# A change to a kernel

A Trainium2 kernel in raw Bass. Each change is traced through the code before it is run; then its result is given, and at the end why.

## The inputs

From the reference program:

~~~python
D_MODEL = 1024
BATCH = 1
SEQ = 256
DEPTH = 1
N_MOD = 6
EPS = 1e-6
GM_CHUNK = 128
GM_HEAD = 128
GM_GROUPS = D_MODEL // GM_HEAD
GM_WIDTH = GM_GROUPS * GM_HEAD
SSM_INNER = 2 * D_MODEL
SSM_HEAD_DIM = 64
SSM_HEADS = SSM_INNER // SSM_HEAD_DIM
SSM_GROUPS = 8
SSM_STATE = 128
SSM_CONV = 4
SSM_CHUNK = 128
CONV_DIM = SSM_INNER + 2 * SSM_GROUPS * SSM_STATE
D_FF = 4 * D_MODEL
IN_SIZES = (GM_WIDTH, GM_WIDTH, SSM_INNER, CONV_DIM, SSM_HEADS, D_MODEL, D_MODEL)
IN_WIDTH = sum(IN_SIZES)
DEPTH_2 = 2
N_MIXERS = 3
D_FF_2 = 2816
LN_EPS = 1e-5
DEEPNORM_ALPHA = (2 * DEPTH_2) ** 0.25
DEEPNORM_BETA = (8 * DEPTH_2) ** -0.25
A_HEADS = 8
A_HEAD_DIM = D_MODEL // A_HEADS
MOBA_BLOCK = 256
MOBA_TOPK = 3
MOBA_Q_CHUNK = 32
REL_BUCKETS = 32
REL_MAX_EXACT = REL_BUCKETS // 2
REL_MAX_DIST = 128
POOL_WINDOWS = (2, 4, 8, 16)
POOL_GROUP = D_MODEL // len(POOL_WINDOWS)
C_HEADS = 4
C_HEAD_DIM = D_MODEL // C_HEADS
C_CONV = 4
C_CHUNK = 64
_drawn_inputs = setup_inputs
def setup_inputs(seed=0):
    out = dict(first_inputs(seed))
    for name, value in second_inputs(seed + 1).items():
        if name != "x":
            out[name + "_2"] = value
    return out
def setup_inputs(seed=0):
    import zlib
    import numpy as np
    out = dict(_drawn_inputs(seed))
    spreads = {}
    factors = {'b_mod': 3.4,
     'gm_norm_w': 22.004,
     'gm_bs': 4.761,
     'conv_b': 8.0,
     'd_skip': 6.682,
     'ssm_norm_w': 6.571,
     'rel_bias_2': 4.799}
    for name, (base, spread) in spreads.items():
        noise = np.random.default_rng([zlib.crc32(name.encode()), seed]).standard_normal(out[name].shape)
        drawn = base * np.exp(spread * noise) if base else spread * noise
        out[name] = jnp.asarray(drawn.astype(out[name].dtype))
    for name, factor in factors.items():
        out[name] = (out[name] * factor).astype(out[name].dtype)
    return out
~~~

## The kernel

This version passes the check below. Parts that the changes do not touch are left out, as marked.

~~~python
import concourse.bass as bass
from concourse import mybir
from contextlib import ExitStack
F32 = mybir.dt.float32
F32R = mybir.dt.float32r
ACT = mybir.ActivationFunctionType
ALU = mybir.AluOpType
AX = mybir.AxisListType
P = 128
T = 256
TT = T // P
D = 1024
KD = D // P
# ... lines 14 to 25 left out
HP = 64
# ... lines 27 to 54 left out
PLAN = (
# ... lines 56 to 68 left out
DENSE = [panel for panel in PLAN if panel[0] != "mod"]
MODS = len(PLAN) - len(DENSE)
# ... lines 71 to 91 left out
    return mixed + sum(s[2] for s in STAGES[:stage] if s[3] in COUNTED[sem])
FIRST_PANEL = [sum(map(panels_of, STAGES[:n])) for n in range(len(STAGES) + 1)]
FIRST_GROUP = [sum(s[2] for s in STAGES[:n] if s[3] != "tokens") for n in range(len(STAGES) + 1)]
PANELS = FIRST_PANEL[-1]
AT = {panel: n for n, panel in enumerate(DENSE)}
MOD_ORDER = [j for name, j, p in PLAN if name == "mod" and p == 0]
def previous_groups():
    holder, before_it = {}, {}
    for stage, g, p in DENSE:
        if p == 0:
            for h, bank in enumerate(PLAN_BANKS[stage, g]):
                before_it[stage, g, h] = holder.get(bank)
            for h, bank in enumerate(PLAN_BANKS[stage, g]):
                holder[bank] = (stage, g, h)
    return before_it
BANK_BEFORE = previous_groups()
GROUP_ORDER = {}
for _stage, _g, _p in DENSE:
    if _p == 0:
        GROUP_ORDER.setdefault(_stage, []).append(_g)
DENSE_ORDER = [(_stage, _g) for _stage, _g, _p in DENSE if _p == (3 if _stage == "branch_ssm" else 1)]
def taken_count(stage, g, h):
    return 2 * GROUP_ORDER[stage].index(g) + h + 1
PAIRS = 2 * SSM_GROUPS
FILL = AT["gate_a", 0, 0]
def fill_halves(n):
    first = 3 * (n // 2) + (2 if n % 2 else 0)
    return [(FILL + k // 2, k % 2) for k in range(first, first + (1 if n % 2 else 2))]
HEADS_TURNED = {2: (0,), 3: (1,), 4: (2,), 5: (3,), 6: (4,), 7: (5,), 8: (6,), 9: (7,)}
HEADS_SCORED = {0: (0, 1), 2: (2,), 3: (3,), 4: (4,), 5: (5,), 6: (6,), 7: (7,)}
HEADS_SUMMED = {4: (0,), 5: (1,), 6: (2,), 7: (3,), 9: (4,), 10: (5,), 11: (6, 7)}
COLS, _at = {}, 0
for _name, _n in (("b_mod", 48), ("gm_norm", 8), ("conv_b", 32), ("conv_w", 32 * CONV), ("ssm_norm", 16),
                  ("final", 8), ("ln_g", 48), ("ln_b", 48), ("pool_scale", 8), ("d_skip", 16)):
    COLS[_name] = _at
    _at += _n
NCOLS = _at
def two_blocks(nc, panels, x_in, c_in, cols_in, heads_in, ws_in, bs_in, wdt_in, rel_in, onehot_in, inv_in,
               skew, out):
    ctx = ExitStack()
    with ctx:
        def sb(name, shape, dt=F32, stack=ctx):
            return stack.enter_context(nc.sbuf_tensor(name, shape, dt))
        raw = sb("raw", [P, RAW, PANEL])
        w_hi = sb("w_hi", [P, SPLIT, PANEL], F32R)
        w_lo = sb("w_lo", [P, SPLIT, PANEL], F32R)
        ev = sb("ev", [P, 2, BANKS, T])
        XS = sb("XS", [P, KD, 2, T])
        st = sb("st", [P, 4, T])
        part = sb("part", [P, 2, T])
        ident = sb("ident", [P, P])
        ident_r = sb("ident_r", [P, P], F32R)
        never = sb("never", [P, P], F32R)
        ones = sb("ones", [P, P])
        mean_w = sb("mean_w", [P, P])
        gmean_w = sb("gmean_w", [P, P])
        cols = sb("cols", [P, NCOLS])
        tiny = sb("tiny", [P, 2])
        mod = sb("mod", [P, 48])
        phase = ExitStack()
        H = sb("H", [P, KD, 2, T], F32R, phase)
        rev_stack = ExitStack()
        rev = sb("rev", [P, HEADS, BIAS_COLS], F32, rev_stack)
        rev_stack.close()
# ... lines 156 to 161 stand in the diff
        v_nat = sb("v_nat", [P, KD, TT, P], F32, sgu)
        sgu.close()
        gm_stack = ExitStack()
        YA = sb("YA", [P, KD, 2, T], F32R, gm_stack)
        gm_stack.close()
        MX = sb("MX", [P, KD, 2, T], F32R, phase)
        early = ExitStack()
        onehot_r = sb("onehot_r", [33, BIAS_COLS], F32R, early)
        rel_r = sb("rel_r", [33, 2, HEADS], F32R, early)
        sb("over_xbc0", [P, 4 * T - BIAS_COLS - 2 * HEADS], F32, early)
        c_f = sb("c_f", [P, KD], F32, early)
        rel = sb("rel", [33, HEADS], F32, early)
        onehot = sb("onehot", [33, BIAS_COLS], F32, early)
        wdt = sb("wdt", [P, KD, 32], F32, early)
        sb("over_xbc1", [P, 4 * T - KD - HEADS - BIAS_COLS - 32 * KD], F32, early)
        mod_row = sb("mod_row", [P, 4 * CHUNK], F32, early)
# ... lines 178 to 184 stand in the diff
        heads = sb("heads", [P, 2, 32], F32, phase)
        c_r = sb("c_r", [P, KD, COPY], F32, phase)
        cb = sb("cb", [P, 2, 3 * P], F32, phase)
        wdt_r = sb("wdt_r", [P, KD, 2, 32], F32R, phase)
        dtv = sb("dtv", [P, 5, TT, 32], F32, phase)
        ea = sb("ea", [P, 32], F32, phase)
        cum_r = sb("cum_r", [64, T], F32R, phase)
        pick_r = sb("pick_r", [64, 32], F32R, phase)
        phase.close()
        yb_stack = ExitStack()
        YB = sb("YB", [P, 16, 2, T], F32R, yb_stack)
        yb_stack.close()
        second = ExitStack()
        sb("H_again", [P, KD, 2, T], F32, second)
        near = sb("near", [P, HEADS, T], F32, second)
        mlp = ExitStack()
        HH = sb("HH", [P, 32, 2, T], F32R, mlp)
        mlp.close()
        attn = ExitStack()
        qk = sb("qk", [P, 16, T], F32, attn)
        AO = sb("AO", [P, KD, 2, T], F32R, attn)
        v_tok = sb("v_tok", [P, TT, D], F32, attn)
        probs = sb("probs", [P, 4, 3 * P], F32, attn)
        probs_t = sb("probs_t", [P, 4, 3 * P], F32, attn)
        sm = sb("sm", [P, HEADS, 8], F32, attn)
        attn.close()
        pooling = ExitStack()
        PG = sb("PG", [P, KD, 2, T], F32R, pooling)
        pu = sb("pu", [P, KD, PAD + T], F32, pooling)
        pw = sb("pw", [P, 20, PAD + T], F32, pooling)
        pooled = sb("pooled", [P, KD, T], F32, pooling)
        pooling.close()
        inv_stack = ExitStack()
        sb("inv_skip", [P, 32, 2, T], F32, inv_stack)
        inv = sb("inv", [P, 4, 16], F32, inv_stack)
        inv_stack.close()
        second.close()
        banks = ctx.enter_context(nc.psum_tensor("banks", [P, 2 * BANKS, CHUNK], F32))
        def sem(name):
            return ctx.enter_context(nc.semaphore(name))
        loaded = [sem(f"panel_loaded_{r}") for r in range(RAW)]
        panel_hi, panel_lo, half_used = sem("panel_hi"), sem("panel_lo"), sem("half_used")
        taken, activated = sem("banks_taken"), sem("activated")
        operand_hi, operand_lo = sem("operand_hi"), sem("operand_lo")
        first_bank_done = sem("first_bank_done")
        half_taken = {name: sem(f"{name}_taken") for name in GROUP_ORDER}
        bank_done, bank_x = sem("bank_done"), sem("bank_x")
        act_step = sem("act_step")
        vec_step = sem("vec_step")
        S = {n: sem(n) for n in (
            "x_loaded params_loaded c_loaded late_loaded consts_ready c_silu c_zero "
            "v_folded x_folded rel_hi rel_split v_log mod_used mod_summed mod_rowed mod_turned mod_taken ws_loaded dt_got silu_done mix_sum "
# ... lines 237 to 243 stand in the diff
            "conv_first conv_tap tiny_set v_copied s_done s_biased s_max p_exp p_norm "
            "pt_done pt_copied o_done o_hi o_lo "
            "pool_hi pool_lo pool_f pads_clear pool_y_hi pool_y_lo inv_loaded x_stored").split()}
        block = ctx.enter_context(nc.Block())
        xb = XS[:, :, 0, :]
        sq = XS[:, :, 1, :]
        ev8 = ev[:, :, :, :].rearrange("p a b t -> p (a b) t")
        def mod_bank(j):
            k = MOD_ORDER.index(j)
            return MOD_AT[k % 2 if k < 4 else 0]
        def decay(n):
            flat = ev[:, :, :, :].rearrange("p a b t -> p (a b t)")
            return flat[:, n % 2 * 6 * P:(n % 2 + 1) * 6 * P]
        def mod_rows(j):
            k = MOD_ORDER.index(j)
            if k == len(MOD_ORDER) - 1:
                return part[:, :, :].rearrange("p a t -> p (a t)")
            return mod_row[:, k % 4 * CHUNK:k % 4 * CHUNK + CHUNK]
        def xdt(g, t):
            return XS[:, 4 + 2 * (g % 2) + t, 1, :]
        def stat_bank(stage):
            if stage in ("x", "v"):
                return {"x": 4, "v": 7}[stage]
            return BANKS * ((FIRST_GROUP[INDEX[stage] + 1] - 1) % 2)
        att_group = FIRST_GROUP[INDEX["att_out"]] % 2
        NEAR, FAR = BANKS * att_group, BANKS * (1 - att_group)
        def value_bank(g, t):
            return (NEAR, FAR + 2)[g] + t
        def score_bank(h):
            return FAR + h % 2
        def head_bank(h):
            return NEAR + (2 if h == HEADS - 1 else 3)
        def att_half(i):
            return FIRST_PANEL[INDEX["vals"]] + i // 2, i % 2
        POOLED = FIRST_PANEL[INDEX["pool_group"]]
        def pool_bank(n, b):
            return BANKS * ((FIRST_GROUP[INDEX["pool_group"]] + n) % 2) + b
        def by_group(t):
            return t.rearrange("p (g b) t -> p g b t", b=BANKS)
        def need(eng, s, value):
            if not (isinstance(value, int) and value <= 0):
                eng.wait_ge(s, value)
        def groups(eng, s, body):
            n = STAGES[s][2]
            if n >= 4:
                with eng.Fori(0, n // 2) as turn:
                    body(2 * turn, 0, turn)
                    body(2 * turn + 1, 1, turn)
                if n % 2:
                    body(n - 1, 0, None)
            else:
                for g in range(n):
                    body(g, g % 2, None)
        def by_bank(s, g):
            return STAGES[s][0] in NORMED and isinstance(g, int) and g == STAGES[s][2] - 1
        def bank_count(s, b):
            return (BANKS - 1) * NORMED.index(STAGES[s][0]) + b + 1
        def split_slot(s, u, p):
            return (FIRST_PANEL[s] + 2 * u + p) % SPLIT
        def raw_turn(q):
            return (q + MODS) // RAW
        def ahead(s, g, u, turn, p):
            q = FIRST_PANEL[s] + 2 * g + p + SPLIT
            place = FIRST_PANEL[s] + 2 * u + p + SPLIT
# ... lines 308 to 311 left out
        def raw_place(q):
            whole = PLAN.index(DENSE[q]) if q < len(DENSE) else q + MODS
            return whole % RAW, q % SPLIT, whole // RAW
# ... lines 315 to 335 left out
                return
            for q in range(FIRST_PANEL[s], FIRST_PANEL[s + 1]):
                a = q + SPLIT
                last = q == FIRST_PANEL[s + 1] - 1
                alone = last and STAGES[s][0] in NORMED
                if a < PANELS and not alone:
                    split(a, a % RAW, a % SPLIT, raw_turn(a), halves=(0,) if last else (0, 1))
                for g in range(n):
                    if through(s, g) == q + 1:
                        take_up(s, g, (FIRST_GROUP[s] + g) % 2)
                if a < PANELS and last and not alone:
                    split(a, a % RAW, a % SPLIT, raw_turn(a), halves=(1,))
        def split_after(split, stage_name, half):
            q = FIRST_PANEL[INDEX[stage_name] + 1] - 1 + SPLIT
            if q < PANELS:
                split(q, *raw_place(q), halves=(half,))
        @block.sync
        def _(sp):
            sp.dma_start(c_f[:, :], c_in).then_inc(S["c_loaded"], 16)
            sp.dma_start(rel[0:32, :], rel_in).then_inc(S["rel_loaded"], 16)
            sp.dma_start(onehot[:, :], onehot_in).then_inc(S["rel_loaded"], 16)
            sp.dma_start(cols[:, :], cols_in).then_inc(S["params_loaded"], 16)
            sp.dma_start(xb, x_in).then_inc(S["x_loaded"], 16)
            for r in range(RAW):
                sp.dma_start(raw[:, r, :], panels[r]).then_inc(loaded[r], 16)
            for q in range(RAW, len(PLAN) + RAW):
                name, g, p = PLAN[q - RAW]
                if name == "mod" and MOD_ORDER.index(g) < ROWS:
                    sp.wait_ge(S["mod_used"], 2 * MOD_ORDER.index(g) + p + 1)
                elif name == "mod":
                    sp.wait_ge(S["mod_summed"], 2 * (MOD_ORDER.index(g) - ROWS) + p + 1)
                else:
                    sp.wait_ge(panel_lo, 2 * (AT[name, g, p] + 1))
                sp.dma_start(raw[:, q % RAW, :], panels[q]).then_inc(loaded[q % RAW], 16)
            def refill(n, r):
                sp.wait_ge(panel_lo, 2 * (RAW * n + r - RAW - MODS + 1))
                sp.dma_start(raw[:, r, :], panels[RAW * n + r]).then_inc(loaded[r], 16)
            whole = PANELS + MODS
            with sp.Fori(len(PLAN) // RAW + 1, whole // RAW) as n:
                for r in range(RAW):
                    refill(n, r)
            for q in range(whole // RAW * RAW, whole):
                refill(q // RAW, q % RAW)
            for g in range(4):
                sp.wait_ge(S["norm_x"], KD * 5 + 2 * (g + 1))
                two = slice(2 * g, 2 * g + 2)
                sp.dma_start(out[:, two, :], xb[:, two, :]).then_inc(S["x_stored"], 16)
            sp.wait_ge(S["x_stored"], 64)
        @block.gpsimd
        def _(pool):
            pool.memset(c_r[:, :, :], 0.0).then_inc(S["c_zero"], 1)
            pool.memset(ident[:, :], 0.0).then_inc(S["consts_ready"], 1)
            pool.memset(ones[:, :], 1.0).then_inc(S["consts_ready"], 1)
            pool.memset(mean_w[:, :], 1.0 / D).then_inc(S["consts_ready"], 1)
            pool.memset(gmean_w[:, :], 1.0 / T).then_inc(S["consts_ready"], 1)
            pool.memset(tri[:, :], 1.0).then_inc(S["consts_ready"], 1)
            pool.wait_ge(S["consts_ready"], 5)
            pool.affine_select(out=ident[:, :], in_=ident[:, :], compare_op=ALU.not_equal, fill=1.0,
                               base=0, pattern=[[-1, P]], channel_multiplier=1).then_inc(S["consts_ready"], 1)
            pool.affine_select(out=tri[:, :], in_=tri[:, :], compare_op=ALU.is_ge, fill=0.0,
                               base=0, pattern=[[1, P]], channel_multiplier=-1).then_inc(S["consts_ready"], 1)
            pool.wait_ge(S["consts_ready"], 7)
            pool.memset(rel[32:33, :], MASKED).then_inc(S["rel_masked"], 1)
            pool.dma_start(wdt[:, :, :], wdt_in).then_inc(S["late_loaded"], 16)
# ... lines 400 to 412 stand in the diff
            pool.tensor_tensor(sq[:, 0:2, :], sq[:, 0:2, :], sq[:, 2:4, :], ALU.add).then_inc(S["v_folded"], 1)
            def gating(m):
                pool.wait_ge(S["y_skip"], m + 1)
                pool.tensor_tensor(xbc[:, m, :], xbc[:, m, :], z_t[:, m, :], ALU.mult).then_inc(S["y_gated"], 1)
            def y_lo(g):
                two = slice(2 * g, 2 * g + 2)
                pool.wait_ge(S["y_hi"], g + 1)
                pool.tensor_tensor(YB[:, two, 1, :], xbc[:, two, :], YB[:, two, 0, :], ALU.subtract)\
                    .then_inc(S["y_lo"], 1)
            for n in range(PAIRS):
                if n >= 2:
                    gating(n - 2)
                pool.wait_ge(S["exp_done"], 4 * (n + 1))
                pool.wait_ge(S["cb_copied"], n // 2 + 1)
                two = decay(n).rearrange("p (r i) -> p r i", r=2)
                pool.tensor_tensor(two, two, cb[:, n // 2 % 2, :].unsqueeze(1).to_broadcast([P, 2, 3 * P]),
                                   ALU.mult).then_inc(S["m_done"], 1)
                if 11 <= n < 15:
                    y_lo(n - 11)
            gating(PAIRS - 2)
            gating(PAIRS - 1)
            for g in range(4, SSM_GROUPS):
                y_lo(g)
            pool.wait_ge(half_used, 2 * FIRST_PANEL[INDEX["out"]])
            row = HEADS * BIAS_COLS - 1
            skewed = skew.rearrange("q n -> (q n)")[P - 1:P - 1 + P * row].rearrange("(q n) -> q n", n=row)
            for h in range(HEADS):
                pool.dma_start(near[:, h, :], skewed[:, h * BIAS_COLS:h * BIAS_COLS + T]).then_inc(S["near_loaded"], 16)
            def add_first_group(n):
                k = n - 2
                done = BANKS * SUMMED_AHEAD.index(NORMED[k])
                pool.wait_ge(taken, FIRST_GROUP[INDEX[NORMED[k]]] + 1)
                pool.wait_ge(S["squares"], KD * n + BANKS)
                pool.wait_ge(S["stat_sums"], n)
                total = part[:, :, :]
                for b in range(1, 5):
                    if b > 1:
                        pool.wait_ge(S["norm_part"], done + b - 1)
                    if b >= BANKS:
                        pool.wait_ge(S["squares"], KD * n + b + 1)
                    pool.tensor_tensor(total, XS[:, 0, :, :] if b == 1 else total, XS[:, b, :, :], ALU.add)\
                        .then_inc(S["norm_part"], 1)
            pool.wait_ge(half_used, 2 * FIRST_PANEL[INDEX["ff1"]])
            pool.dma_start(inv[:, :, :], inv_in).then_inc(S["inv_loaded"], 16)
            add_first_group(3)
            for i in range(6):
                if NORMED[i + 2] in SUMMED_AHEAD:
                    add_first_group(4 + i)
                if NORMED[i + 2] == "down2":
                    pool.wait_ge(half_used, 2 * FIRST_PANEL[INDEX["pool_in"]])
                    pool.memset(pu[:, :, 0:PAD], 0.0).then_inc(S["pads_clear"], 1)
                    pool.memset(pw[:, :, 0:PAD], 0.0).then_inc(S["pads_clear"], 1)
                if i < 5:
                    pool.wait_ge(S["norm_lo"], KD * (4 + i))
                for m in range(KD if i < 5 else 0):
                    at = COLS["ln_b"] + KD * i + m
                    pool.tensor_scalar(xb[:, m, :], xb[:, m, :], cols[:, at:at + 1], None, ALU.add)\
                        .then_inc(S["norm_x"], 1)
        @block.tensor
        def _(pe):
            def products(group_u, q, panel_slot, operand, k, starts, stops, chunks=range(4), ready=None, each=None):
                def product(b, c):
                    acc = banks[:, BANKS * group_u + b, 0:T]
                    at = c * CHUNK + b * P
# ... lines 477 to 581 left out
            def mod_columns(j):
# ... lines 583 to 588 left out
                for m in range(4):
                    last = pe.matmul(banks[:, mod_bank(j), m:m + 1], mod_rows(j)[:, m * P:m * P + P], ones[:, 0:1],
                                     start=True, stop=True)
                last.then_inc(S["mod_turned"], 1)
            def stats(n, mean, stage=None):
                b = stat_bank(stage)
                if stage in NORMED:
# ... lines 596 to 598 left out
                    def whole(at, i, start):
# ... lines 600 to 602 left out
                    if mean:
                        if not late:
                            whole(mean_at, 0, True)
# ... lines 606 to 610 left out
                    if not late:
                        whole(square_at, 1, True)
                    pe.wait_ge(S["squares"], KD * n + KD - 1)
                    pe.matmul(square_at, mean_w[:, :], sq[:, KD - 2, :], start=late, stop=False)
                    if late:
                        whole(mean_at, 0, False).then_inc(S["mean_sum"], 1)
                        whole(square_at, 1, False)
# ... lines 618 to 622 left out
                pe.matmul(banks[:, b, T:2 * T], mean_w[:, :], sq[:, 1, :], start=False, stop=True)                    .then_inc(S["stat_sums"], 1)
            def keep_busy(n, bank):
                for _ in range(n):
                    pe.matmul(banks[:, bank, 0:T], ident_r[:, :], never[:, :].unsqueeze(1).to_broadcast([P, 2, P]),
                              start=True, stop=True)
            def busy_border(stage):
                k, bank = NORMED.index(stage) + 1, stat_bank(stage) + 3
                keep_busy(6, bank)
                pe.wait_ge(S["stat_var"], k + 2)
                keep_busy(7, bank)
                pe.wait_ge(S["stat_root"], k + 2)
                keep_busy(4, bank)
                pe.wait_ge(S["norm_y"], KD * k + 1)
                keep_busy(4, bank)
                pe.wait_ge(S["norm_hi"], KD * k + 1)
                keep_busy(3, bank)
            def bias_rows(first, n):
                for h in range(first, first + n):
                    if h >= 2:
                        pe.wait_ge(S["rev_other" if h % 2 else "rev_copied"], h // 2)
                    to = banks[:, 1 + h % 2, :]
                    pe.matmul(to, rel_r[:, 0, h:h + 1].to_broadcast([33, P]), onehot_r[:, :], start=True, stop=False)
                    pe.matmul(to, rel_r[:, 1, h:h + 1].to_broadcast([33, P]), onehot_r[:, :], start=False, stop=True)\
                        .then_inc(S["rev_done"], 1)
            pe.wait_ge(S["consts_ready"], 7)
            pe.wait_ge(S["rel_split"], 2)
            bias_rows(0, HEADS)
            pe.wait_ge(S["c_silu"], 1)
            mod_panel(2, 0)
            mod_panel(2, 1)
            stats(0, False, "x")
            mod_panel(0, 0)
            mod_panel(0, 1)
            mod_columns(2)
            mod_columns(0)
            pe.wait_ge(S["rev_copied"], HEADS // 2)
            pe.wait_ge(S["rev_other"], HEADS // 2)
            def dt_projection():
                pe.wait_ge(S["wdt_lo"], 1)
                for t in range(TT):
                    acc = banks[:, 7, t * 64:t * 64 + 64]
                    for k in range(KD):
                        pe.matmul(acc, H[:, k, 0, t * P:t * P + P], wdt_r[:, k, :, :].rearrange("p a h -> p (a h)"),
                                  start=k == 0, stop=False)
                        last = pe.matmul(acc[:, 0:32], H[:, k, 1, t * P:t * P + P], wdt_r[:, k, 0, :],
                                         start=False, stop=k == KD - 1)
                last.then_inc(S["dt_raw"], 1)
            def v_sums():
                pe.wait_ge(S["v_folded"], 2)
                pe.wait_ge(S["dt_got"], 1)
                for m in range(2):
                    last = pe.matmul(banks[:, 7, T:2 * T], mean_w[:, :], sq[:, m, :], start=m == 0, stop=m == 1)
                last.then_inc(S["stat_sums"], 1)
            def v_turned(j):
                pe.wait_ge(S["sgu_vn"], 2 * j + 2)
                if j == 3:
                    pe.wait_ge(S["sgu_vcopy"], 1)
                for m in (2 * j, 2 * j + 1):
                    for t in range(TT):
                        last = pe.transpose(banks[:, 5 + j % 3, (m % 2 * TT + t) * P:(m % 2 * TT + t + 1) * P],
                                            v_t[:, m, t * P:t * P + P], ident[:, :])
                last.then_inc(S["sgu_vt"], 1)
            MIX_BANK = (6, 7, 5, 6)
            def v_mixed(j):
# ... lines 687 to 697 stand in the diff
                pe.wait_ge(S["dt_a"], 1)
                pe.wait_ge(S["sgu_y"], 4)
                pe.matmul(banks[:, 5, 0:32], tri[:, :], a_v[:, 0, :], start=True, stop=True)
                pe.matmul(banks[:, 5, 32:64], ones[:, :], a_v[:, 0, :], start=True, stop=False)
                pe.matmul(banks[:, 5, 32:64], tri[:, :], a_v[:, 1, :], start=False, stop=True)
                for rows in (slice(0, 32), slice(32, 64)):
# ... lines 704 to 711 stand in the diff
            mod_panel(3, 0)
            plan_half(AT["v", 0, 0], 1, H, normed_x)
            mod_panel(3, 1)
            for half in range(2):
                plan_half(AT["v", 1, 0], half, H)
            mod_columns(3)
            plan_half(AT["u", 0, 0], 0, H)
            mod_columns(1)
            plan_half(AT["u", 0, 0], 1, H)
            turned = 4
            for stage, g, p in PLAN[PLAN.index(("v", 0, 1)):PLAN.index(("gate_a", 0, 0))]:
                if stage == "mod":
                    continue
                q = AT[stage, g, p]
                plan_half(q, 0, H, normed_x if (stage, g) == ("v", 0) else None)
                if turned < 12 and PLAN.index(("mod", MOD_ORDER[turned], 1)) < PLAN.index((stage, g, p)):
                    mod_columns(MOD_ORDER[turned])
                    turned += 1
                plan_half(q, 1, H, normed_x if (stage, g) == ("v", 0) else None)
                after = (stage, g, p)
                if after == ("v", 1, 1):
                    dt_projection()
                if after == ("u", 1, 0):
                    v_sums()
                if after == ("z", 0, 1):
                    pe.wait_ge(S["ws_masked"], 1)
                    for j in range(3):
                        v_turned(j)
                if after == ("xbc", 4, 0):
                    v_turned(3)
                if after == ("xbc", 4, 1):
                    v_mixed(0)
                    v_mixed(1)
                if after == ("z", 1, 0):
                    v_mixed(2)
                    v_mixed(3)
                if after == ("z", 2, 0):
                    running_sums()
            B = xbc[:, 16:24, :]
            C = xbc[:, 24:32, :]
            def scores_and_tokens(g):
                if g:
                    pe.wait_ge(S["cb_copied"], g)
                if g >= 2:
                    pe.wait_ge(S["y_var"], g - 1)
                pe.matmul(banks[:, 3, 0:T], B[:, g, 0:P], C[:, g, :], start=True, stop=True)
                pe.matmul(banks[:, 3, T:3 * P], B[:, g, P:T], C[:, g, P:T], start=True, stop=True)\
                    .then_inc(S["cb_done"], 1)
                if g:
                    pe.wait_ge(S["xdt_done"], 2 * g)
                for t in range(TT):
                    for m in range(2):
                        last = pe.transpose(banks[:, 4, (2 * t + m) * P:(2 * t + m + 1) * P],
                                            xbc[:, 2 * g + m, t * P:t * P + P], ident[:, :])
                last.then_inc(S["xt_done"], 1)
            def decay_rows(n):
                for r in range(2):
                    if n:
                        pe.wait_ge(S["exp_done"], 4 * (n - 1) + 2 * (r + 1))
                    h = 2 * n + r
                    pick = pick_r[:, h:h + 1].to_broadcast([64, P])
                    for at, tokens in ((0, slice(0, T)), (T, slice(P, T))):
                        to = banks[:, 5 + r, at:at + tokens.stop - tokens.start]
                        pe.matmul(to, pick, cum_r[:, tokens], start=at == 0, stop=False)
                    diagonal = banks[:, 5 + r, :].rearrange("p (a i) -> p a i", i=P)[:, 0:3:2, :]
                    last = pe.matmul(diagonal, ident_r[:, :], never[:, :].unsqueeze(1).to_broadcast([P, 2, P]),
                                     start=False, stop=True)
                last.then_inc(S["row_done"], 1)
            def head_outputs(n):
# ... lines 781 to 786 left out
                for r in range(2):
                    to = banks[HP * r:HP * r + HP, 7, 0:T]
                    cut = slice((n % 2 * 2 + r) * HP, (n % 2 * 2 + r + 1) * HP)
                    pe.matmul(to, xdt(g, 0)[:, cut], m_of[:, r * 3 * P:r * 3 * P + T], start=True, stop=False)
                    last = pe.matmul(to[:, P:T], xdt(g, 1)[:, cut], m_of[:, r * 3 * P + T:(r + 1) * 3 * P],
# ... lines 792 to 801 left out
            pe.wait_ge(S["cum_lo"], 1)
            pe.wait_ge(S["cum_got"], 1)
            pe.wait_ge(S["ident_r_ready"], 1)
            pe.wait_ge(S["never_set"], 1)
            pe.wait_ge(S["pick_set"], 1)
# ... lines 807 to 846 left out
            def value_half(g, p, half):
# ... lines 848 to 851 left out
                for t in range(TT):
                    to, tokens = banks[:, value_bank(g, t), :], slice(t * P, t * P + P)
                    for c in (2 * half, 2 * half + 1):
                        k, w = 4 * p + c, slice(c * CHUNK, c * CHUNK + CHUNK)
                        pe.matmul(to, H[:, k, 0, tokens], w_lo[:, q % SPLIT, w], start=k == 0, stop=False)
                        pe.matmul(to, H[:, k, 1, tokens], w_hi[:, q % SPLIT, w], start=False, stop=False)
                        last = pe.matmul(to, H[:, k, 0, tokens], w_hi[:, q % SPLIT, w], start=False, stop=k == KD - 1)
# ... lines 859 to 874 left out
            def att_scores(h):
# ... lines 876 to 879 left out
                to = banks[:, score_bank(h), :]
                pe.matmul(to[:, 0:P], qk[:, h, 0:P], qk[:, 8 + h, 0:P], start=True, stop=True)
                pe.matmul(to[:, P:3 * P], qk[:, h, P:T], qk[:, 8 + h, :], start=True, stop=True)\
# ... lines 883 to 890 left out
            def att_values(h):
# ... lines 892 to 895 left out
                to = banks[:, head_bank(h), :]
                pe.matmul(to[:, 0:T], v_tok[:, 0, h * P:h * P + P], probs_t[:, h % 4, 0:T], start=True, stop=False)
                pe.matmul(to[:, P:T], v_tok[:, 1, h * P:h * P + P], probs_t[:, h % 4, T:3 * P],
# ... lines 899 to 948 left out
        def _(act):
# ... lines 950 to 1040 left out
            act.activation(wdt_r[:, :, 0, :], wdt[:, :, :], ACT.Copy).then_inc(S["wdt_hi"], 1)
# ... lines 1042 to 1085 left out
            def copy_turned(j):
                act.wait_ge(S["sgu_vt"], j + 1)
                act.activation(v_nat[:, 2 * j:2 * j + 2, :, :].rearrange("p m t d -> p (m t d)"),
# ... lines 1089 to 1092 left out
            def logs_and_roots():
                act.preload_act_table_set("natural_log_exp_and_others")
                act.activation(ea[:, :], heads[:, 1, :], ACT.Exp).then_inc(S["dt_ea"], 1)
                act.wait_ge(S["dt_y"], 1)
                act.activation(dtv[:, 0, :, :], dtv[:, 0, :, :], ACT.Exp).then_inc(S["dt_exp"], 1)
# ... lines 1098 to 1101 left out
            def dt_log():
                act.wait_ge(S["dt_one"], 1)
                act.activation(dtv[:, 0, :, :], dtv[:, 0, :, :], ACT.Ln).then_inc(S["dt_ln"], 1)
            owed = None
            for q in range(AT["u", 0, 0], FILL):
# ... lines 1107 to 1114 left out
                if after == ("z", 2, 1):
                    act.wait_ge(S["cum_done"], 1)
                    act.activation(cum_r[:, :], banks[0:64, 6, 0:T], ACT.Copy).then_inc(S["cum_hi"], 1)
# ... lines 1118 to 1174 left out
            act.wait_ge(S["cum_got"], 1)
# ... lines 1176 to 1252 left out
            for i in range(14):
                if i in (3, 7):
                    act.wait_ge(half_used, 2 * FIRST_PANEL[INDEX["vals"]] + i + 1)
                    for t in range(TT):
# ... lines 1257 to 1312 left out
        def _(vec):
# ... lines 1314 to 1321 left out
            def split(q, r, sl, turn, behind=None, halves=(0, 1)):
                for half in halves:
                    w = slice(half * PANEL // 2, (half + 1) * PANEL // 2)
                    vec.wait_ge(panel_hi, 2 * q + half + 1)
                    vec.tensor_tensor(w_lo[:, sl, w], raw[:, r, w], w_hi[:, sl, w], ALU.subtract).then_inc(panel_lo, 1)
# ... lines 1327 to 1350 left out
            def lo_into(dest, blocks=BANKS):
                view = dest.rearrange("p (g b) a t -> p g b a t", b=blocks)
                def post(s, g, G):
                    vec.wait_ge(operand_hi, before("operand", s) + g + 1)
                    vec.tensor_tensor(view[:, g, :, 1, :], ev[:, G, 0:blocks, :], view[:, g, :, 0, :], ALU.subtract)\
# ... lines 1356 to 1417 left out
            def centred(stage, m):
                vec.tensor_tensor(xb[:, m, :], xb[:, m, :], banks[:, stat_bank(stage), 0:T], ALU.subtract)\
                    .then_inc(S["norm_centred"], 1)
            def variance(n, mean, eps, stage=None):
# ... lines 1422 to 1426 left out
                if mean:
                    step(vec.scalar_tensor_tensor(st[:, 1, :], banks[:, b + 1, 0:T], eps, st[:, 3, :], ALU.add, ALU.subtract))
# ... lines 1429 to 1436 left out
            def apply_norm(k, dest, scale, bias, stage_name, mean=False, operand=True):
# ... lines 1438 to 1442 left out
                def lo(m):
                    vec.wait_ge(S["norm_hi"], KD * k + m + 1)
                    if bias is None:
                        ins = vec.tensor_tensor(H[:, m, 1, :], dest[:, m, :], H[:, m, 0, :], ALU.subtract)
                    else:
                        ins = vec.scalar_tensor_tensor(H[:, m, 1, :], dest[:, m, :], bias[:, m:m + 1], H[:, m, 0, :],
                                                       ALU.add, ALU.subtract)
# ... lines 1450 to 1468 left out
            def mod_sums(j, p):
# ... lines 1470 to 1473 left out
                to = mod_rows(j)
                for c in range(4):
                    weights, by = raw[:, q % RAW, c * CHUNK:c * CHUNK + CHUNK], c_r[:, 4 * p + c, 0:1]
                    if c == 0 and p == 0:
                        step(vec.tensor_scalar(to, weights, by, None, ALU.mult))
                    elif c < 3:
                        step(vec.scalar_tensor_tensor(to, weights, by, to, ALU.mult, ALU.add))
                    else:
                        vec.scalar_tensor_tensor(to, weights, by, to, ALU.mult, ALU.add).then_inc(S["mod_summed"], 1)
                vec.wait_ge(S["mod_summed"], 2 * (k - ROWS) + p + 1)
            def mod_column(j):
                at = 4 * j
                to, bias = mod[:, at:at + 4], cols[:, COLS["b_mod"] + at:COLS["b_mod"] + at + 4]
                vec.wait_ge(S["mod_turned"], MOD_ORDER.index(j) + 1)
                if j in (2, 3, 8, 9):
                    ins = vec.scalar_tensor_tensor(to, banks[:, mod_bank(j), 0:4], 1.0, bias, ALU.add, ALU.add)
                else:
                    ins = vec.tensor_tensor(to, banks[:, mod_bank(j), 0:4], bias, ALU.add)
                ins.then_inc(S["mod_taken"], 1)
            def x_normed(blocks):
                for m in list(blocks) + [None]:
# ... lines 1495 to 1497 left out
                    if m != blocks[0]:
                        b = blocks[-1] if m is None else m - 1
                        vec.wait_ge(S["norm_hi"], b + 1)
                        vec.scalar_tensor_tensor(H[:, b, 1, :], ev8[:, b, :], mod[:, b:b + 1], H[:, b, 0, :], ALU.add,
                                                 ALU.subtract).then_inc(S["norm_lo"], 1)
# ... lines 1503 to 1508 left out
            vec.tensor_tensor(rel_r[:, 1, :], rel[:, :], rel_r[:, 0, :], ALU.subtract).then_inc(S["rel_split"], 1)
# ... lines 1510 to 1531 left out
            vec.tensor_tensor(pick_r[:, :], ident[0:64, 0:32], ident[0:64, 32:64], ALU.add).then_inc(S["pick_set"], 1)
            vec.wait_ge(S["wdt_hi"], 1)
            vec.tensor_tensor(wdt_r[:, :, 1, :], wdt[:, :, :], wdt_r[:, :, 0, :], ALU.subtract).then_inc(S["wdt_lo"], 1)
# ... lines 1535 to 1547 left out
            def dt_argument():
                vec.wait_ge(S["dt_raw"], 1)
                raw_dt = banks[:, 7, 0:P].rearrange("p (t a h) -> p t a h", t=TT, a=2)
                step(vec.tensor_copy(scratch, raw_dt[:, :, 1, :]))
                step(vec.tensor_tensor(y_v, raw_dt[:, :, 0, :], scratch, ALU.add))
                step(vec.tensor_tensor(y_v, y_v, heads[:, 0, :].unsqueeze(1).to_broadcast([P, TT, 32]), ALU.add))
                vec.scalar_tensor_tensor(scratch, y_v, -1.0, y_v, ALU.mult, ALU.min).then_inc(S["dt_y"], 1)
                vec.wait_ge(S["dt_y"], 1)
                vec.engine_nop().then_inc(S["dt_got"], 1)
            def dt_plus_one():
                vec.wait_ge(S["dt_exp"], 1)
                vec.tensor_scalar(scratch, scratch, 1.0, None, ALU.add).then_inc(S["dt_one"], 1)
            def dt_and_a():
                vec.wait_ge(S["dt_ln"], 1)
                step(vec.scalar_tensor_tensor(dt_v, y_v, 0.0, scratch, ALU.max, ALU.add))
                vec.wait_ge(S["dt_ea"], 1)
                vec.scalar_tensor_tensor(a_v, dt_v, -1.0, ea[:, :].unsqueeze(1).to_broadcast([P, TT, 32]),
                                         ALU.mult, ALU.mult).then_inc(S["dt_a"], 1)
            def running_sums():
                vec.wait_ge(S["cum_done"], 1)
                vec.tensor_scalar(ncum, banks[:, 5, 0:64].rearrange("p (t h) -> p t h", t=TT), -1.0, None, ALU.mult)\
                    .then_inc(S["cum_got"], 1)
                vec.wait_ge(S["cum_hi"], 1)
                vec.tensor_tensor(cum_r[32:64, :], banks[32:64, 6, 0:T], cum_r[32:64, :], ALU.subtract)\
                    .then_inc(S["cum_lo"], 1)
# ... lines 1573 to 1583 left out
            def sgu_rest(j):
                two = slice(2 * j, 2 * j + 2)
                vec.wait_ge(S["sgu_hi"], j + 1)
                vec.tensor_tensor(YA[:, two, 1, :], u_t[:, two, :], YA[:, two, 0, :], ALU.subtract).then_inc(S["sgu_lo"], 1)
# ... lines 1588 to 1640 left out
            def tokens_times_dt(g):
# ... lines 1642 to 1644 left out
                for t in range(TT):
                    vec.tensor_tensor(xdt(g, t).rearrange("p (h d) -> p h d", h=4),
                                      banks[:, 4, t * T:t * T + T].rearrange("p (h d) -> p h d", h=4),
                                      dtv[:, 2, t, 4 * g:4 * g + 4].unsqueeze(2).to_broadcast([P, 4, HP]),
# ... lines 1649 to 1685 left out
            def mixed_rest(g, h):
                two = slice(BANKS * g + 2 * h, BANKS * g + 2 * h + 2)
                vec.wait_ge(operand_hi, 2 * g + h + 1)
                vec.scalar_tensor_tensor(MX[:, two, 1, :], ev8[:, two, :], 0.5, MX[:, two, 0, :], ALU.mult, ALU.subtract)\
# ... lines 1690 to 1764 left out
            def head_rest(h):
                vec.wait_ge(S["o_hi"], h + 1)
                vec.tensor_tensor(AO[:, h, 1, :], banks[:, head_bank(h), 0:T], AO[:, h, 0, :], ALU.subtract)\
# ... lines 1768 to 1799 left out
            def pool_means(n):
                g, edge = 1 - n, max(WINDOWS)
                vec.wait_ge(S["inv_loaded"], 16)
                for w in (2 * g, 2 * g + 1):
                    b, sums = slice(2 * w, 2 * w + 2), pw[:, LEVEL[w]:LEVEL[w] + 2, PAD:]
                    mark(vec.tensor_tensor(pooled[:, b, 0:edge], sums[:, :, 0:edge],
                                           inv[:, w, :].unsqueeze(1).to_broadcast([P, 2, edge]), ALU.mult))
                    step(vec.scalar_tensor_tensor(pooled[:, b, edge:T], sums[:, :, edge:T], 1.0 / WINDOWS[w],
                                                  pu[:, b, PAD + edge:], ALU.mult, ALU.subtract))
                b = slice(BANKS * g, BANKS * g + BANKS)
                vec.tensor_tensor(pooled[:, b, 0:edge], pooled[:, b, 0:edge], pu[:, b, PAD:PAD + edge], ALU.subtract)\
                    .then_inc(S["pool_f"], 1)
            def pool_rest(n):
                b = slice(BANKS * (1 - n), BANKS * (2 - n))
                vec.wait_ge(S["pool_hi"], n + 1)
                vec.tensor_tensor(PG[:, b, 1, :], pooled[:, b, :], PG[:, b, 0, :], ALU.subtract).then_inc(S["pool_lo"], 1)
            def pool_scaled(n):
                for b in range(BANKS):
                    at = COLS["pool_scale"] + BANKS * (1 - n) + b
                    vec.wait_ge(S["pool_y_hi"], BANKS * n + b + 1)
                    vec.scalar_tensor_tensor(H[:, BANKS * n + b, 1, :], banks[:, pool_bank(n, b), 0:T], cols[:, at:at + 1],
                                             H[:, BANKS * n + b, 0, :], ALU.mult, ALU.subtract)\
# ... lines 1822 to 1848 left out
def kernel(**inputs):
# ... lines 1850 to 1896 left out
    arrays = {
# ... lines 1898 to 1903 left out
        "bs": f["gm_bs"][0].reshape(1, -1),
# ... lines 1905 to 1917 left out
~~~

## The check

Each version is built for the chip and then run in the instruction-level simulator with its race detector on. The run must end, and the outputs must be finite and agree with the reference within bounds. A version can fail by a data race, a semaphore race, a deadlock, NaN or inf, wrong values, a read of memory that it has not written, or a refusal by the build. The simulator fills memory that was never written with NaN and refuses most reads of bytes that still belong to an earlier tile.

## Change 1, to the kernel above

~~~diff
--- before.py
+++ after.py
@@ -156,6 +156,10 @@
         z_t = sb("z_t", [P, 16, T], F32, phase)
         gate_a = sb("gate_a", [P, KD, T], F32, phase)
         u_t = gate_a
+        early_b = ExitStack()
+        bs_r = sb("bs_r", [33, KD * P], F32R, early_b)
+        ones_r = sb("ones_r", [33, P], F32R, early_b)
+        early_b.close()
         gate_b = sb("gate_b", [P, KD, T], F32, phase)
         sgu = ExitStack()
         v_t = sb("v_t", [P, KD, T], F32, sgu)
@@ -178,7 +182,7 @@
         sb("over_xbc4", [P, 4, T], F32, early)
         ws = sb("ws", [P, KD, P], F32, early)
         sb("over_xbc6", [P, 4, T], F32, early)
-        bs = sb("bs", [1, KD * P], F32, early)
+        bs = sb("bs", [33, KD * P], F32, early)
         early.close()
         xbc = sb("xbc", [P, 32, T], F32, phase)
         tri = sb("tri", [P, P], F32, phase)
@@ -237,7 +241,7 @@
             "norm_whole stat_log mean_sum x_early squares stat_sums stat_var stat_root stat_mean norm_part norm_centred norm_y norm_hi norm_lo norm_x "
             "ident_r_ready "
             "sgu_vn sgu_vt sgu_vcopy sgu_mix sgu_y sgu_hi sgu_lo ws_masked "
-            "wdt_hi wdt_lo dt_raw dt_y dt_exp dt_one dt_ln dt_ea dt_a pick_set cum_done cum_got cum_hi cum_lo "
+            "wdt_hi wdt_lo dt_raw dt_y dt_exp dt_one dt_ln dt_ea dt_a pick_set bs_clear bs_rounded bs_split cum_done cum_got cum_hi cum_lo "
             "cb_done cb_copied xt_done xdt_done row_done exp_done never_set m_done y_done y_skip "
             "y_gated y_sq y_sums y_var y_root y_f y_hi y_lo "
             "rel_loaded rel_masked rev_done rev_copied rev_other rev_stored near_loaded "
@@ -400,13 +404,21 @@
             pool.dma_start(heads[:, :, :], heads_in).then_inc(S["late_loaded"], 16)
             pool.wait_ge(half_used, 2 * AT["u", 0, 0])
             pool.dma_start(ws[:, :, :], ws_in).then_inc(S["ws_loaded"], 16)
-            pool.dma_start(bs[:, :], bs_in).then_inc(S["ws_loaded"], 16)
+            pool.memset(bs[:, :], 0.0).then_inc(S["bs_clear"], 1)
+            pool.wait_ge(S["bs_clear"], 1)
+            pool.dma_start(bs[0:1, :], bs_in).then_inc(S["ws_loaded"], 16)
+            pool.dma_start(bs[32:33, :], bs_in).then_inc(S["ws_loaded"], 16)
             pool.wait_ge(S["rev_copied"], HEADS // 2)
             pool.wait_ge(S["rev_other"], HEADS // 2)
             pool.dma_start(skew.rearrange("q (h t) -> q h t", t=BIAS_COLS), rev[:, :, :]).then_inc(S["rev_stored"], 16)
-            pool.wait_ge(S["ws_loaded"], 32)
+            pool.wait_ge(S["ws_loaded"], 48)
             pool.affine_select(out=ws[:, :, :], in_=ws[:, :, :], compare_op=ALU.is_ge, fill=0.0, base=0,
                                pattern=[[0, KD], [1, P]], channel_multiplier=-1).then_inc(S["ws_masked"], 1)
+            pool.tensor_copy(ones_r[:, :], ones[0:33, :]).then_inc(S["bs_rounded"], 1)
+            pool.tensor_copy(bs_r[:, :], bs[:, :]).then_inc(S["bs_rounded"], 1)
+            pool.wait_ge(S["bs_rounded"], 2)
+            pool.tensor_tensor(bs_r[32:33, :], bs[32:33, :], bs_r[32:33, :], ALU.subtract).then_inc(S["bs_split"], 1)
+            pool.wait_ge(S["bs_split"], 1)
             pool.wait_ge(S["squares"], 2 * KD)
             pool.tensor_tensor(sq[:, 0:4, :], sq[:, 0:4, :], sq[:, 4:8, :], ALU.add).then_inc(S["v_folded"], 1)
             pool.wait_ge(S["v_folded"], 1)
@@ -687,11 +699,14 @@
                 pe.wait_ge(S["sgu_vcopy"], (2, 3, 4, 4)[j])
                 if j == 3:
                     pe.wait_ge(S["sgu_y"], 1)
+                pe.wait_ge(S["bs_split"], 1)
+                whole = banks[:, MIX_BANK[j], :].rearrange("p (m t i) -> p m t i", m=2, t=TT)
+                biases = bs_r[:, 2 * j * P:(2 * j + 2) * P].rearrange("q (m i) -> q m i", m=2)
+                pe.matmul(whole, ones_r[:, :], biases.unsqueeze(2).to_broadcast([33, 2, TT, P]), start=True, stop=False)
                 for m in (2 * j, 2 * j + 1):
                     for t in range(TT):
-                        to = banks[:, MIX_BANK[j], (m % 2 * TT + t) * P:(m % 2 * TT + t + 1) * P]
-                        pe.matmul(to, v_nat[:, m, t, :], ws[:, m, :], start=True, stop=False)
-                        last = pe.matmul(to, ones[0:1, :], bs[0:1, m * P:m * P + P], start=False, stop=True)
+                        last = pe.matmul(whole[:, m % 2, t, :], v_nat[:, m, t, :], ws[:, m, :], start=False,
+                                         stop=m % 2 == 1 and t == 1)
                 last.then_inc(S["sgu_mix"], 1)
             def running_sums():
                 a_v = dtv[:, 3, :, :]
@@ -704,8 +719,7 @@
                     pe.matmul(banks[rows, 6, 0:P], a_v[:, 0, :], tri[:, :], start=True, stop=True)
                     pe.matmul(banks[rows, 6, P:T], a_v[:, 0, :], ones[:, :], start=True, stop=False)
                     last = pe.matmul(banks[rows, 6, P:T], a_v[:, 1, :], tri[:, :], start=False, stop=True)
-                last\
-                    .then_inc(S["cum_done"], 1)
+                last.then_inc(S["cum_done"], 1)
             def normed_x(k):
                 pe.wait_ge(S["norm_lo"], k + 1)
             plan_half(AT["v", 0, 0], 0, H, normed_x)
~~~

### Trace

1. The hunks, in order.
- Allocation: `early_b` opens after `gate_a`, holds `bs_r` [33, 1024] and `ones_r` [33, 128], both F32R, and closes before `gate_b`.
- `bs` goes from 1 to 33 partitions with the same row length.
- Semaphores `bs_clear`, `bs_rounded`, `bs_split` are added.
- Pool: a memset of `bs`, two DMAs in place of one, the `ws_loaded` target 32 becomes 48, then two copies, a subtract and waits.
- PE `v_mixed`: one bias product over the whole bank `MIX_BANK[j]`, then four accumulating products.
- `running_sums`: a line join only.

2. Where do `bs_r` and `ones_r` lie? `early_b.close()` comes just before `gate_b = sb("gate_b", [P, KD, T], F32, phase)`, so `gate_b` starts at the same address. `gate_b` takes 8*256*4 = 8192 bytes per partition; `bs_r` takes 4096 and `ones_r` 512, together 4608. Both end inside `gate_b`, and no later address moves.

3. Does anything else occupy those bytes early? `rev` is opened after `H`, and its place is then taken by `z_t`. A bias row is written to one bank row of 512, so `rev` is 8*512*4 = 16384 bytes, exactly the 16*256*4 = 16384 of `z_t`. It stops before `gate_a`, and so before `gate_b`. `v_t`, `v_nat`, `YA` and `MX` start after `gate_b`. `YB` begins at `H` and covers 32 KiB, which is `H` plus `z_t`. `near` lies over `z_t`. Larger tiles such as `HH` are used only long afterwards. No printed early access touches the new bytes.

4. Can a write of `gate_b` overtake PE's last read of `bs_r`? That last read is in `v_mixed(3)`, issued at `after == ("z", 1, 0)`. The loop containing it runs over `PLAN` only up to `("gate_a", 0, 0)`, and `FILL = AT["gate_a", 0, 0]` starts the panels used as filler among the pairs. The bodies that write `gate_b` and most of `PLAN` are left out. By the names, the `gate_b` results come from PE products issued after this loop, and matmuls complete in program order as the Trainium skill's TensorE page states, so a drain that waits on those products comes after the read. This rests on `gate_b` not being scratch in unseen lines; nothing printed uses it so.

5. `bs` widened: `over_xbc6` and `bs` still take 4096 bytes each, and `xbc` lies over them later, `bs` under blocks 28 to 31. The memset now also touches partitions 1 to 32. The printed `early` tiles are separate columns of one stack, so none shares those bytes. Previously PE read `bs` inside `v_mixed`; now only Pool does, before `bs_split`. PE waits `bs_split >= 1` before every v_mixed product, so whatever ordered the writes of `xbc` blocks 28 to 31 behind PE's old read also orders them behind Pool's reads. `ws` is still read by PE as before.

6. The Pool sequence by values. The memset raises `bs_clear` to 1 and the queue waits on it, so both DMAs issue on cleared bytes. The DMAs to rows 0 and 32 are disjoint, each [1, 1024] from `bs_in`, which is `reshape(1, -1)`. `ws_loaded` receives 16 from `ws`, 16 and 16: 48. Waiting for the full 48 means all three have landed; no smaller printed wait on it remains.

7. Then `ones_r` is copied from `ones[0:33, :]`, ready since the `consts_ready` wait of 7, and `bs_r` from all 33 rows of `bs`. Is any row unwritten? Rows 1 to 31 are zeros from the memset, and rows 0 and 32 hold the biases. `bs_rounded` reaches 2 only when both copies end, since both raise it by 1. The subtract reads row 32 of `bs` and `bs_r` and overwrites that row of `bs_r`; its wait stands before it, which answers the GPSIMD warning that consecutive Pool instructions are not a barrier between cores. `bs_split` then becomes 1.

8. Legality on Pool: every operand is SBUF, and starts are partitions 0 and 32. An F32R output from Pool with mixed F32 and F32R inputs already appears in `y_lo`, into `YB`. `tensor_copy` is a listed Pool operation. Row 0 holds the rounded bias and row 32 the rounded remainder, so the rows sum to the bias to well beyond single rounded precision.

9. A cycle? Pool reaches the new work after `half_used` for `u`, `rev_copied` and `rev_other`, none of which needs `v_mixed`. PE's wait on `bs_split` comes after its `ws_masked` wait. `v_folded` follows `bs_split` in Pool's queue, and PE needs it in `v_sums` after ("u", 1, 0). Pool's path up to `bs_split` needs from PE only `half_used` of the panels before `u` and the bias rows, which PE issues earlier. The wait closes without a loop.

10. The bias product, j = 0: `whole` is bank 6 as [128, 2, 2, 128], 512 fp32, exactly one bank. `biases` is columns 0 to 255 as [33, 2, 128], with a zero-step t, giving [33, 2, 2, 128]. Contraction is 33 rows, stationary `ones_r` [33, 128], both F32R. Element (m, t, i) receives bias m*128+i for each output partition, as `bs[0:1, m * P:m * P + P]` did. For j = 3 the columns are 768 to 1023, within 1024, into bank 6 again. j = 1 uses bank 7 and 256 to 511; j = 2 uses bank 5.

11. Accumulation. Does `start=True` once serve all four blocks? The Trainium skill's PSUM page says the first matmul clears the bank's bits and sets them on its own columns, here all 512. The four later products with `start=False` then add, each on its own 128 columns. `v_nat` and `ws` stay F32; PSUM accumulates fp32 in either case. `stop` is set only on m odd, t 1; that page says the last flag has no effect on hardware, and in `dt_projection` likewise the last product, with the stop, is on columns 0 to 31 only, while columns 32 to 63 have no stop of their own before they are read.

12. Bank hazards: the first product now writes the whole bank at once. For j = 0, 1, 2, 3 it comes after `sgu_vcopy` 2, 3, 4, 4, and for j = 3 after `sgu_y >= 1`, the reader of bank 6. The old products covered the same 512 columns after the same waits. `v_turned` used banks 5, 6, 7, 5, so 2 copies free bank 6, 3 free bank 7, 4 free bank 5. `sgu_mix` is still raised by the last product. Clean.

13. Weighing: no fault is found. The riskiest new access is PE's read of `bs_r` in bytes that become `gate_b`. On the writing side `pe.wait_ge(S["bs_split"], 1)` closes it; on the reuse side the closing is PE's order before the gate stages, with the gate drains unseen. A data race there would be the likeliest failure. The forecast is a pass.

Verdict before the run: it passes the check (chance of passing: 86 in 100).

### Result

The version passed the check. It also gave the right result on a Trainium2 chip.

## Why change 1 passed

A near version failed with a data race:

~~~text
RaceCondition: Serialization hazard (Pool instruction with Q7 core 0 reading SBUF partitions 32-47 then Pool instruction with Q7 core 2 reading SBUF partitions 32-47): the earlier instruction is Pool instruction #25 and engine Pool is only synchronized with Pool instructions through #24 when the current instruction issues; two Q7 cores both reading, or both writing, the same 16 SBUF partitions at the same time can corrupt data and hang the Pool engine (seen on trn2 hardware). Make the Pool engine wait for the earlier instruction's completion before it issues the current one.
Earlier instruction:
[cut]
~~~

From that version to this one:

~~~diff
--- before.py
+++ after.py
@@ -419,4 +419,5 @@
             pool.wait_ge(S["bs_rounded"], 2)
             pool.tensor_tensor(bs_r[32:33, :], bs[32:33, :], bs_r[32:33, :], ALU.subtract).then_inc(S["bs_split"], 1)
+            pool.wait_ge(S["bs_split"], 1)
             pool.wait_ge(S["squares"], 2 * KD)
             pool.tensor_tensor(sq[:, 0:4, :], sq[:, 0:4, :], sq[:, 4:8, :], ALU.add).then_inc(S["v_folded"], 1)
@@ -719,6 +720,5 @@
                     pe.matmul(banks[rows, 6, P:T], a_v[:, 0, :], ones[:, :], start=True, stop=False)
                     last = pe.matmul(banks[rows, 6, P:T], a_v[:, 1, :], tri[:, :], start=False, stop=True)
-                last\
-                    .then_inc(S["cum_done"], 1)
+                last.then_inc(S["cum_done"], 1)
             def normed_x(k):
                 pe.wait_ge(S["norm_lo"], k + 1)
~~~

The tightest place is a change of start partition on Pool. `pool.tensor_tensor(bs_r[32:33, :], bs[32:33, :], bs_r[32:33, :], ALU.subtract)` starts at partition 32, so its Q7 core 0 serves partitions 32-47. The next Pool compute instruction, `pool.tensor_tensor(sq[:, 0:4, :], sq[:, 0:4, :], sq[:, 4:8, :], ALU.add)`, starts at 0, so there core 2 serves 32-47. The tensors differ; the partitions do not.

The rule comes from the message: two cores both reading, or both writing, the same 16 partitions at once can corrupt data and hang Pool. Pool must wait for the earlier instruction before issuing the later.

`pool.wait_ge(S["bs_split"], 1)` does that. The near version lacked it. Its `pool.wait_ge(S["squares"], 2 * KD)` remained, but the message shows that this did not cover the earlier instruction: #25, with Pool synchronized only through #24. The printed text is cut before naming the pair, but the subtract is the only printed Pool compute instruction that reads from partition 32, the `sq` addition is the next one on Pool, and this wait is the only functional difference. The join of `last.then_inc(S["cum_done"], 1)` is inert.

On the other side, `pool.wait_ge(S["bs_rounded"], 2)` keeps the copies, which start at 0, apart from the subtract.

The trace in hindsight. The deciding spot was only half reached. Step 7 rightly closed the copies against the subtract with `bs_rounded`, and step 8 noted "starts are partitions 0 and 32", but neither examined the subtract against the following `sq` addition. Step 9 mentions that `v_folded` follows `bs_split` without giving the wait's purpose on Pool, and step 13 ranked PE's read as riskiest instead.

Step 9 is false in "Pool reaches the new work after half_used for u, rev_copied and rev_other": the memset and both bias DMAs come before the `rev_copied` and `rev_other` waits. Its conclusion survives.

Step 4 rested on left-out lines; the pass settles that doubt for the simulator, and the chip gave the right result too.

To carry over. When an added Pool compute instruction starts at a partition other than 0, check that Pool waits for completion between it and each Pool compute neighbour with another start partition, even where the tensors are unrelated.
